# A change to a kernel

A Trainium2 kernel in raw Bass. Each change is traced through the code before it is run; then its result is given, and at the end why.

## The inputs

From the reference program:

~~~python
D_MODEL = 1024
BATCH = 1
SEQ = 256
DEPTH = 2
N_MIXERS = 2
D_FF = 4 * D_MODEL
RMS_EPS = 1e-6
NEG_INF = -1e30
GDN_HEADS = D_MODEL // 128
GDN_DK = 128
GDN_DV = 128
GDN_CONV = 5
GDN_CHUNK = 64
GDN_QKV = GDN_HEADS * (2 * GDN_DK + GDN_DV)
GDN_IN = GDN_QKV + GDN_HEADS * GDN_DV + 4 * GDN_HEADS
DSWA_CONFIGS = ((128, 1), (512, 4), (2048, 16))
DSWA_HEADS_PER_GROUP = 6
DSWA_HEAD_DIM = 64
DSWA_HEADS = len(DSWA_CONFIGS) * DSWA_HEADS_PER_GROUP
DSWA_WIDTH = DSWA_HEADS * DSWA_HEAD_DIM
REL_BUCKETS = 32
REL_MAX_DIST = 1024
N_LAYERS_A = (DEPTH + 1) // 2
N_LAYERS_B = DEPTH // 2
N_HEADS_MLA = 8
QK_NOPE = 64
QK_ROPE = 32
V_HEAD = 64
Q_RANK = 384
KV_RANK = 256
ROPE_THETA = 10000.0
Q_BLOCK = 128
MLA_WIDTH = N_HEADS_MLA * V_HEAD
POOL_WINDOWS = (2, 4, 8, 16)
POOL_GROUPS = 4
POOL_GROUP = 128
POOL_WIDTH = POOL_GROUPS * POOL_GROUP
POOL_OUT_GROUP = D_MODEL // POOL_GROUPS
CONV_HEADS = 8
CONV_HEAD_DIM = 64
CONV_WIDTH = CONV_HEADS * CONV_HEAD_DIM
CONV_K = 3
def setup_inputs(seed=0):
    out = dict(first_inputs(seed))
    for name, value in second_inputs(seed + 1).items():
        if name != "x":
            out[name + "_2"] = value
    return out
def setup_inputs(seed=0):
    import zlib
    import numpy as np
    out = dict(_drawn_inputs(seed))
    spreads = {}
    factors = {'rel_bias': 5.699,
     'gdn_norm_w': 3.651,
     'b_mod_2': 3.316,
     'b_gate_2': 8.0,
     'q_norm_g_2': 8.0,
     'w_uq_2': 2.718,
     'kv_norm_g_2': 8.0,
     'pool_scale_2': 5.067,
     'norm2_g_2': 3.663}
    for name, (base, spread) in spreads.items():
        noise = np.random.default_rng([zlib.crc32(name.encode()), seed]).standard_normal(out[name].shape)
        drawn = base * np.exp(spread * noise) if base else spread * noise
        out[name] = __import__('jax').numpy.asarray(drawn.astype(out[name].dtype))
    for name, factor in factors.items():
        out[name] = (out[name] * factor).astype(out[name].dtype)
    return out
~~~

## The kernel

This version passes the check below. Parts that the changes do not touch are left out, as marked.

~~~python
from contextlib import ExitStack
import math
import numpy as np
import concourse.bass as bass
from concourse import mybir
ALU = mybir.AluOpType
ACT = mybir.ActivationFunctionType
F32 = mybir.dt.float32
F32R = mybir.dt.float32r
I32 = mybir.dt.int32
U32 = mybir.dt.uint32
U8 = mybir.dt.uint8
AX = mybir.AxisListType.X
P = 128
D = 1024
KC = D // P
T = 256
TT = T // P
EPS = 1e-6
GH = 8
# ... lines 21 to 53 left out
U_QKV, U_Z, U_AB, U_GOUT = 0, 6, 8, 9
# ... lines 55 to 121 left out
def program(nc, A, out, stop=None):
    with ExitStack() as ctx:
        sb = lambda n, s, d=F32: ctx.enter_context(nc.sbuf_tensor(n, s, d))
        sems = {}
        def sem(n):
            if n not in sems:
                sems[n] = ctx.enter_context(nc.semaphore(n))
            return sems[n]
# ... lines 130 to 136 left out
        X = sb("x_resid", [P, TT, D])
        XN, XN_R = both("x_normed", [P, TT, D])
        HT, HT_R = both("h_featmajor", [P, KC, T])
# ... lines 140 to 145 left out
        nhalf = sb("neg_half", [P, 64])
        ar, ar_r = both("arena", [P, 20480])
# ... lines 148 to 152 left out
        ident, ones = base[:, 0:P], base[:, P:2 * P]
# ... lines 154 to 169 left out
        def bank(b, n=512):
            return PS[:, b, 0:n]
        def pair(b, w):
            return PS[:, b, :].rearrange("p (a w) -> p a w", w=w)
# ... lines 174 to 177 left out
        Z = c(TT, D)
# ... lines 179 to 181 left out
        NW = c(P)
# ... lines 183 to 189 left out
        RQV = c(TT, 16)
        DTB = c(16); ALOG = c(16)
        SPT = c(6, 32)
# ... lines 193 to 195 left out
        OA = Carve(top)
        O_ACC = OA(TT, GH, P)
        GJ = OA.at
        lanes = []
        for _ in range(2):
# ... lines 201 to 233 left out
        GR = c(D)
# ... lines 235 to 289 left out
        nlev_ = len(LEVELS)
        small_at = lambda l, i: XN[:, 0, (l * 4 + i) * P:(l * 4 + i + 1) * P].rearrange("p (h c) -> p h c", c=Q32)
        small = [dict(AN=small_at(l, 0), Tm=small_at(l, 1), U=small_at(l, 2), PP=small_at(l, 3)) for l in range(2)]
        quads = [slice(Q32 * b, Q32 * (b + 1)) for b in range(4)]
# ... lines 294 to 300 stand in the diff
        def full(eng, n, turns=0):
            eng.wait_ge(w_full[n % RING], (turns + (n // RING + 1)) * 16)
        def colof(name, i):
            return COLS[:, COL[name] + i:COL[name] + i + 1]
# ... lines 305 to 307 left out
        def _(sp):
# ... lines 309 to 321 left out
            for n, group in enumerate(ROWS):
                at = 0
                for name, cnt in group:
# ... lines 325 to 327 left out
                    sp.dma_start(XN[at:at + cnt, 1, n * P:(n + 1) * P],
# ... lines 329 to 340 left out
            sp.dma_start(NW, A["gdn_norm_w"].partition_broadcast(P)[:, 0]).then_inc(sem("gdn_in"), 16)
# ... lines 342 to 352 left out
            for u in range(2):
                load(U_GOUT + u, halves(A["gdn_w_out"][0], u))
# ... lines 355 to 424 left out
        def W(n, b, parts=P):
            a = SLOT // b
            return ring[n % RING][0:parts, 0:a * b].rearrange("p (a b) -> p a b", b=b)
# ... lines 428 to 433 left out
        def _(pe):
# ... lines 435 to 437 left out
            def used(ins, n):
                ins.then_inc(w_free[n % RING], 1)
# ... lines 440 to 484 left out
            def turn(ch):
                pe.wait_ge(sem("silu"), ch + 1)
                if ch >= 2:
                    if ch - 2 < 16:
                        pe.wait_ge(sem("sq_done"), ch - 1)
                    if ch - 2 >= GH:
                        pe.wait_ge(sem("tok_done"), ch - 1 - GH)
# ... lines 492 to 501 left out
            def gate_step(it, k):
# ... lines 503 to 505 left out
                ins = mm(bank(3), HT[:, k, t * P:(t + 1) * P], W(U_Z + u, 512)[:, k, :],
                         start=k == 0, stop=k == KC - 1, skip_group_check=True)
                if k == KC - 1:
                    if t == 0:
                        ins.then_inc(sem("tok_mm"), 1)
                    else:
                        used(ins, U_Z + u)
            full(pe, U_AB)
            for t in range(TT):
                for k in range(KC):
                    ins = mm(PS[:, 6, t * 32:(t + 1) * 32], HT[:, k, t * P:(t + 1) * P],
                             ring[U_AB % RING][:, k * 32:(k + 1) * 32], start=k == 0, stop=k == KC - 1)
            used(ins, U_AB)
            pe.wait_ge(sem("gs_ready"), 1)
            for g in range(4):
                if g >= 2:
                    pe.wait_ge(sem("knt_done"), g - 1)
                for hh in range(2):
                    for t in range(TT):
                        ins = nc.tensor.transpose(pair(4 + g % 2, P)[:, hh * 2 + t], KN[:, 2 * g + hh, t, :], ident)
# ... lines 526 to 536 left out
            for it in range(4):
                d, hg = it // 2, (it % 2) * 4
                fst, snd = (0, 1) if d == 0 else (1, 0)
                if it >= 1:
                    pe.wait_ge(sem("core_done"), it)
                    pe.wait_ge(sem("z_act"), it)
                for l in range(2):
# ... lines 544 to 546 left out
                    for h in range(4):
                        g = d * 8 + hg + h
                        mm(pair(4 * l + 1, P)[:, h], BT[:, l, g:g + 1].to_broadcast([P, P]), ident, start=True, stop=True)
# ... lines 550 to 576 left out
                for q in range(NSMALL, nlev):
# ... lines 578 to 598 left out
                    if q < nlev - 1:
                        gate_step(it, 5)
                        for l in range(2):
                            pe.wait_ge(sem("t_grown"), (it * 5 + q) * 2 + l + 1)
                            for h in range(4):
                                ins = nc.tensor.transpose(pair(4 * l + 2, P)[:, h], lanes[l]["Tm"][:, h], ident)
# ... lines 605 to 612 left out
                pe.wait_ge(sem("kdec"), it + 1)
                for h in range(4):
                    ins = mm(pair(7, P)[:, h], lanes[fst]["Tm"][:, h], VN[:, h], start=True, stop=True)
                ins.then_inc(sem("tail_mm"), 1)
# ... lines 617 to 622 stand in the diff
                    ins = mm(pair(1, P)[:, h], KQT[:, hg + h, 1, snd * P:(snd + 1) * P], SST[:, h], start=True, stop=True)
                ins.then_inc(sem("tail_mm"), 1)
                gate_step(it, 7)
                pe.wait_ge(sem("r1_ready"), 2 * it + 2)
                for h in range(4):
                    ins = mm(pair(6, P)[:, h], lanes[snd]["U"][:, h], R1[:, h], start=True, stop=True)
                ins.then_inc(sem("tail_mm"), 1)
                pe.wait_ge(sem("vn_out"), 2 * it + 2)
# ... lines 631 to 641 stand in the diff
                full(pe, n, turns)
                cnt = lhs.shape[1]
                order = [(kk, b) for b in range(4) for kk in range(cnt)]
                for kk, b in order:
                    t, h = b // 2, b % 2
                    ins = mm(bank(b), lhs[:, kk, t * P:(t + 1) * P], W(n, D)[:, kk, h * 512:(h + 1) * 512],
                             start=first and kk == 0, stop=last and kk == cnt - 1, skip_group_check=True)
# ... lines 649 to 656 stand in the diff
                def parts(i, hf):
                    h = 2 * i + hf
                    pe.wait_ge(sem("w_lo"), 32 * l + h + 1)
                    return WH[h % 4], ring_r[mlp_unit(l, i) % RING][:, hf * HALF:(hf + 1) * HALF]
                def three(o, xh, xl, wh, wl, start, stop):
                    mm(o, xh, wh, start=start, stop=False, skip_group_check=True)
                    mm(o, xl, wh, start=False, stop=False, skip_group_check=True)
                    return mm(o, xh, wl, start=False, stop=stop, skip_group_check=True)
                def up(u, t, b):
# ... lines 666 to 668 left out
                    ts = slice(t * P, (t + 1) * P)
                    for hf in range(2):
                        wh, wl = parts(i, hf)
                        for kk in range(4):
                            k = 4 * hf + kk
                            if u == 0:
                                pe.wait_ge(sem("ht_ready"), 24 * l + 8 + 8 * t + k + 1)
                            c = slice(kk * 512, (kk + 1) * 512)
                            ins = three(bank(b), HTH_R[:, k, ts], HT_R[:, k, ts], wh[:, c], wl[:, c], k == 0, k == KC - 1)
# ... lines 678 to 681 left out
                    else:
                        used(ins, mlp_unit(l, i))
                def down(u, first, last, m=None):
# ... lines 685 to 691 left out
                    for b, k in order:
# ... lines 693 to 696 left out
                        c = slice((k % 2) * D + h * 512, (k % 2) * D + (h + 1) * 512)
                        ts = slice(t * P, (t + 1) * P)
                        ins = three(bank(b), MTH_R[:, k, ts], MT_R[:, k, ts], wh[:, c], wl[:, c], first and k == 0, last and k == 3)
# ... lines 700 to 705 left out
                    used(ins, mlp_unit(l, i))
                def turn(u):
# ... lines 708 to 710 left out
                    for t in range(TT):
                        for cc in range(4):
                            ins = nc.tensor.transpose(pair(6 + cc // 2, P)[:, (cc % 2) * 2 + t], RL[u % 2][:, t, cc * P:(cc + 1) * P], ident)
# ... lines 714 to 742 left out
            def chunk(n):
                u = dswa_unit(n // 3)
                if n % 3 == 0:
                    full(pe, u)
                if n >= 4:
                    pe.wait_ge(sem("chunk_out"), n - 3 + 24)
                for k in range(KC):
                    ins = mm(bank(n % 4, T), W(u, SCOLS)[:, k, (n % 3) * P:(n % 3 + 1) * P], HT[:, k, :],
                             start=k == 0, stop=k == KC - 1)
                if n % 3 == 2:
                    used(ins, u)
                else:
                    ins.then_inc(sem("chunk_mm"), 1)
            def values(g, t):
                n = dswa_unit(6 + g)
                if t == 0:
                    full(pe, n)
                if g == 0:
                    pe.wait_ge(sem("chunk_out"), 17 + t + 24)
                else:
                    pe.wait_ge(sem("tok_out"), 2 * (g - 1) + t + 1 + 4)
                for k in range(KC):
                    ins = mm(bank(t, SCOLS), HT[:, k, :].rearrange("p (m s) -> p s m", s=2)[:, t], W(n, SCOLS)[:, k, :],
# ... lines 766 to 793 left out
            def weighted(j):
                lo, c = 64 * (j % 2), j // 2
                if j % 2 == 0:
                    if j >= 2:
                        pe.wait_ge(sem("s_o_out"), j)
                    pe.wait_ge(sem("tok_out"), 6 + 4)
# ... lines 800 to 802 left out
                for s in range(TT):
                    mm(pair(4, T)[lo:lo + 64, 0], vals(0, s), pt[:, 0, s * T:(s + 1) * T], start=s == 0, stop=s == 1,
                       skip_group_check=True)
# ... lines 806 to 848 left out
            pe.wait_ge(sem("tok_out"), 6 + 4)
# ... lines 850 to 872 left out
            with pe.Fori(0, NL) as L:
# ... lines 874 to 1047 left out
                with pe.Fori(0, NE) as e:
# ... lines 1049 to 1053 left out
                    for m in range(2):
                        if m == 1:
                            pe.wait_ge(sem("he_ready"), ev + 1)
                        for u in range(2):
                            full(pe, v + 2 * m + u, te)
                            for kk in range(4):
                                for j in range(4):
                                    ins = mm(PS[32 * j:32 * j + 32, 4 + m, 0:T], XGE[:, 4 * u + kk, :],
                                             W(v + 2 * m + u, D)[:, kk, j * T:(j + 1) * T],
                                             start=u == 0 and kk == 0, stop=u == 1 and kk == 3, tile_position=(0, 32 * j),
                                             skip_group_check=True)
# ... lines 1065 to 1092 left out
        def _(dve):
            v = nc.vector
            settle = v.drain
            def bc(ap, n):
                return ap.unsqueeze(2).to_broadcast([ap.shape[0], ap.shape[1], n])
            def bm(ap, n):
                return ap.unsqueeze(1).to_broadcast([ap.shape[0], n, ap.shape[1]])
            def mean_square(r, meanwhile=None):
# ... lines 1101 to 1103 left out
                v.tensor_scalar(var[:, 1:2], ssq[:, 1:2], 1.0 / D, EPS, ALU.mult, ALU.add).then_inc(sem("var1"), 1)
# ... lines 1105 to 1107 left out
            def norm(r, j, scale, shift=None, meanwhile=None):
                mean_square(r, meanwhile)
                v.tensor_scalar(XN[:, 1, :], X[:, 1, :], rstd[:, 1:2], None, ALU.mult).then_inc(sem("xn1"), 1)
# ... lines 1111 to 1125 left out
            def norm_split(r, s, scale):
                mean_square(r, lambda: split_rest(s, 0, scale))
                v.tensor_scalar(XN[:, 1, :], X[:, 1, :], rstd[:, 1:2], None, ALU.mult).then_inc(sem("xn1"), 1)
                split_rest(s, 1, scale)
            def residual(n, complete):
                dve.wait_ge(sem("half_mm"), n)
                for b in range(4):
# ... lines 1133 to 1137 left out
                    ins = v.tensor_tensor(xs, bank(b), xs, ALU.add)
                ins.then_inc(sem("x_ready"), 1)
            def low(l, i):
                for hf in range(2):
                    h, slot, at = 2 * i + hf, mlp_unit(l, i) % RING, slice(hf * HALF, (hf + 1) * HALF)
# ... lines 1143 to 1145 left out
            def mod_unit(g):
                n, m = MOD_UNITS[g], g // 2
                acc = MA[m % 2][:, (g % 2) * 512:(g % 2 + 1) * 512]
                full(dve, n)
                if m >= 2:
                    dve.wait_ge(sem("mod_mm"), m - 1)
                for k in range(KC):
                    w = W(n, 512)[:, k, :]
                    if k == 0:
                        ins = v.tensor_scalar(acc, w, CACT[:, 0:1], None, ALU.mult)
                    else:
                        settle()
                        ins = v.scalar_tensor_tensor(acc, w, CACT[:, k:k + 1], acc, ALU.mult, ALU.add)
                ins.then_inc(w_free[n % RING], 1)
            def mod_sum(m, b=6):
                dve.wait_ge(sem("mod_mm"), m + 1)
                for i in range(2):
                    v.tensor_reduce(MSUM[:, 4 * i:4 * i + 4], pair(b + i, P), AX, ALU.add)
                settle()
                v.tensor_tensor(MODC[:].rearrange("p l c -> p (l c)")[:, 8 * m:8 * m + 8], MSUM,
                                PMC[:, PM_AT["b_mod_2"] + 8 * m:PM_AT["b_mod_2"] + 8 * m + 8], ALU.add).then_inc(sem("mod_out"), 1)
# ... lines 1167 to 1171 left out
            def conv(ch):
# ... lines 1173 to 1180 left out
                for k in range(1, 5):
                    settle()
                    ins = v.scalar_tensor_tensor(y, x[:, k:k + T], tap(k), y, ALU.mult, ALU.add)
                ins.then_inc(sem("conv_out"), 1)
            def to_tokens(ch):
                dve.wait_ge(sem("turned"), ch + 1)
                dst = KN[:, ch - GH] if ch < 2 * GH else V[:, ch - 2 * GH]
                v.tensor_copy(dst, pair(4 + ch % 2, P)[:, 0:2]).then_inc(sem("tok_done"), 1)
            for ch in range(24):
                conv(ch)
                if ch - 3 >= GH:
# ... lines 1192 to 1206 left out
            v.tensor_scalar(KRD, ANG, 1.0 / TWO_PI, BIG, ALU.mult, ALU.add)
# ... lines 1208 to 1210 left out
            for cst in (c1, c2_, c3):
                v.scalar_tensor_tensor(ANG, KRD, -cst, ANG, ALU.mult, ALU.add)
                settle()
            v.tensor_scalar(COS, ANG, math.pi / 2, None, ALU.add)
# ... lines 1215 to 1217 left out
            v.scalar_tensor_tensor(COS, KRD, -TWO_PI, COS, ALU.mult, ALU.add)
# ... lines 1219 to 1224 left out
            s2 = [SPT[:, i, :].rearrange("p (t c) -> p t c", c=16) for i in range(6)]
            v.tensor_tensor(s2[0], ab[:, :, 0:16], bm(DTB, 2), ALU.add)
            settle()
            v.scalar_tensor_tensor(s2[1], s2[0], -1.0, s2[0], ALU.mult, ALU.min).then_inc(sem("decay_in"), 1)
            dve.wait_ge(sem("sq_done"), 16)
            v.tensor_scalar(RQK, RQK, 1e-6, None, ALU.add).then_inc(sem("gdn_ms"), 1)
            dve.wait_ge(sem("gdn_rs"), 1)
            for t in range(TT):
                ins = v.tensor_tensor(KN[:, :, t, :], KN[:, :, t, :], bc(RQV[:, t, 8:16], P), ALU.mult)
            ins.then_inc(sem("gs_ready"), 1)
            dve.wait_ge(sem("decay_out"), 1)
            v.scalar_tensor_tensor(s2[5], s2[0], 0.0, s2[3], ALU.max, ALU.add)
            v.tensor_scalar(s2[4], s2[4], 1.0, None, ALU.add)
            settle()
            v.reciprocal(BT, s2[4])
            v.scalar_tensor_tensor(GS, s2[5], -1.0, bm(ALOG, 2), ALU.mult, ALU.mult)
            settle()
            v.tensor_copy(TOT[:, 0, 0, 0:1], GS[:, 0, 0:1]).then_inc(sem("gs_ready"), 1)
            dve.wait_ge(sem("knt_mm"), 4 + 1)
            flat = lambda a: a.rearrange("p a b c -> p (a b c)")
            v.tensor_copy(flat(GC), PS[:, 7, 0:32])
# ... lines 1246 to 1251 stand in the diff
                d, hg = it // 2, (it % 2) * 4
                fst, snd = (0, 1) if d == 0 else (1, 0)
                hs = slice(hg, hg + 4)
                for l in range(2):
                    dve.wait_ge(sem("core_setup"), 2 * it + l + 1)
                    for h in range(4):
                        ins = v.scalar_tensor_tensor(lanes[l]["DT"][:, h], pair(4 * l, P)[:, h], GC[:, d, l, hg + h:hg + h + 1],
                                                     NEGM[:, d, :], ALU.subtract, ALU.add)
                    ins.then_inc(sem("dt_in"), 1)
                for l in range(2):
                    v.tensor_copy(small[l]["U"], bm(EYE32, 4))
                for l in range(2):
# ... lines 1264 to 1275 left out
                    v.copy_predicated(sm["U"], bm(masks32[:, 1 - d, 0], 4), sm["AN"])
                    settle()
                    v.transpose(sm["Tm"].rearrange("p h c -> p (h c)"), sm["U"].rearrange("p h c -> p (h c)")).then_inc(sem("t_ready"), 1)
                v.tensor_tensor(R1, V[:, hs, fst, :], bc(BT[:, fst, d * 8 + hg:d * 8 + hg + 4], P), ALU.mult).then_inc(sem("r1_ready"), 1)
                for q in range(NSMALL):
                    for l in range(2):
                        sm = small[l]
                        dve.wait_ge(sem("q_mm"), (it * 5 + q) * 2 + l + 1)
                        v.copy_predicated(sm["Tm"], bm(masks32[:, d, q + 1], 4),
# ... lines 1285 to 1287 left out
                settle()
                dve.wait_ge(sem("cleared"), it + 1)
                for l in range(2):
                    for r in quads:
# ... lines 1292 to 1300 stand in the diff
                v.tensor_tensor(lanes[fst]["Tm"], KN[:, hs, fst, :], bc(KD_S[:, d, fst, hs], P), ALU.mult).then_inc(sem("kdec"), 1)
                dve.wait_ge(sem("tail_mm"), 6 * it + 3)
                o = O_ACC[:, fst, hs]
                if d == 0:
                    v.tensor_copy(o, pair(2, P))
                else:
                    v.tensor_tensor(o, pair(2, P), o, ALU.add)
                dve.wait_ge(sem("tail_mm"), 6 * it + 4)
                eg = bc(EG[:, d, snd, hs], P)
# ... lines 1310 to 1313 left out
                v.tensor_tensor(R1, R1, bc(BT[:, snd, d * 8 + hg:d * 8 + hg + 4], P), ALU.mult).then_inc(sem("r1_ready"), 1)
# ... lines 1315 to 1318 left out
                o = O_ACC[:, snd, hs]
                if d == 0:
                    v.tensor_tensor(o, pair(7, P), qs, ALU.add).then_inc(sem("core_done"), 1)
                else:
                    v.tensor_tensor(qs, pair(7, P), qs, ALU.add)
# ... lines 1324 to 1357 stand in the diff
            if stop == "gdn":
                return
            def mlp(l):
                def hidden_low(u):
# ... lines 1362 to 1385 left out
            v.tensor_tensor(RV[0:SH, 0:512], PS[0:SH, 6, :], RMK[0:SH, 0:512], ALU.add)
            v.tensor_tensor(RV[0:SH, 512:NREL], PS[0:SH, 7, 0:T], RMK[0:SH, 512:NREL], ALU.add).then_inc(sem("rel_vec"), 1)
            def values(g, t):
# ... lines 1389 to 1392 left out
                v.tensor_copy(SV[:, t, g * SCOLS:(g + 1) * SCOLS], bank(t, SCOLS)).then_inc(sem("tok_out"), 1)
            def biased(j):
# ... lines 1395 to 1398 left out
                for t in range(TT):
                    v.tensor_tensor_reduce(out=SP_[:, j % 2, t, :], in0=bank(6 + t), in1=TZ[:, j % 2, t, :], scale=1.0, scalar=-3e38,
                                           op0=ALU.add, op1=ALU.max, accum_out=MX[:, j % 2, t:t + 1])
# ... lines 1402 to 1491 left out
            with dve.Fori(0, NL) as L:
# ... lines 1493 to 1510 left out
                for t in range(TT):
# ... lines 1512 to 1515 left out
                    v.tensor_copy(CQ[:, t, 0:QR], bank(t, QR)).then_inc(sem("cq_out"), 1)
                for t in range(TT):
# ... lines 1518 to 1521 left out
                    v.tensor_copy(CQ[:, t, QR:QKW], bank(2 + t, KVR)).then_inc(sem("cq_out"), 1)
# ... lines 1523 to 1526 left out
                v.tensor_scalar(VAR2[:, 2:4], SS2[:, 2:4], 1.0 / KVR, EPS, ALU.mult, ALU.add).then_inc(sem("var2"), 1)
# ... lines 1528 to 1566 left out
                def merge(s):
# ... lines 1568 to 1572 left out
                    else:
                        v.tensor_tensor(MTMP, y, sg, ALU.mult)
                        settle()
                        v.tensor_tensor(mg, mg, MTMP, ALU.add).then_inc(sem("merge"), 1)
                for h in range(MH + 1):
                    if h < MH:
                        dve.wait_ge(sem("scores_mm"), L * 8 + h + 1 + NTRI)
                        v.tensor_reduce(MNM[:, h, :], pair(h % 2, T), AX, ALU.max, negate=True).then_inc(sem("row_max"), 1)
# ... lines 1581 to 1604 left out
                v.tensor_reduce(RM, PS[:, 4, 0:TT * NE].rearrange("p (t e) -> p t e", e=NE), AX, ALU.max, negate=True).then_inc(sem("rm"), 1)
# ... lines 1606 to 1636 left out
                for dc in range(1, KC, 2):
                    dve.wait_ge(sem("xg_mm"), L * 8 + dc + 1)
                    v.tensor_scalar(XG[:, dc, :], bank(dc % 4), SCL[:, dc:dc + 1], BIA[:, dc:dc + 1],
                                    ALU.mult, ALU.add).then_inc(sem("xg_out1"), 1)
                settle()
                with dve.Fori(0, NE) as e:
# ... lines 1643 to 1654 left out
                    v.tensor_tensor(HE, bank(5, T), SILG, ALU.mult).then_inc(sem("he_ready"), 1)
                    dve.wait_ge(sem("expert_done"), ev + 1)
                    for u in range(2):
# ... lines 1658 to 1661 left out
                        v.tensor_copy(YS[:, u, :], bank((7, 4)[u])).then_inc(sem("ys_out"), 1)
# ... lines 1663 to 1669 left out
        def _(act):
            a = nc.scalar
            settle = a.drain
            def mean_square(r, x_count):
                if x_count is not None:
                    act.wait_ge(sem("x_half"), x_count)
                a.activation(XN[:, 0, :], X[:, 0, :], ACT.Square, accum_out=ssq[:, 0:1])
                settle()
                a.activation(var[:, 0:1], ssq[:, 0:1], ACT.Identity, scale=1.0 / D, bias=eps[:]).then_inc(sem("var0"), 1)
            def norm_split(r, s, x_count, scale):
                mean_square(r, x_count)
                act.wait_ge(sem("rstd_ready"), r * 2 + 1)
                a.activation(XN[:, 0, :], X[:, 0, :], ACT.Copy, scale=rstd[:, 0:1]).then_inc(sem("xn0"), 1)
# ... lines 1683 to 1687 left out
            def norm(r, j, x_count, scale, shift=None):
                mean_square(r, x_count)
                act.wait_ge(sem("rstd_ready"), r * 2 + 1)
                a.activation(XN[:, 0, :], X[:, 0, :], ACT.Copy, scale=rstd[:, 0:1]).then_inc(sem("xn0"), 1)
                act.wait_ge(sem("ht_psum"), j + 1)
                for dc in range(4):
                    src = pair(4 + dc // 2, T)[:, dc % 2]
                    a.activation(HT[:, dc, :], src, ACT.Identity, scale=scale(dc),
                                 bias=0.0 if shift is None else shift(dc)).then_inc(sem("ht_ready"), 1)
            def high(l, i):
                full(act, mlp_unit(l, i))
                for hf in range(2):
# ... lines 1700 to 1704 left out
                    a.copy(WH[h % 4], ring[mlp_unit(l, i) % RING][:, hf * HALF:(hf + 1) * HALF]).then_inc(sem("hi"), 1)
            act.wait_ge(sem("cols_psum"), 1)
            for n, group in enumerate(ROWS):
                cnt = sum(x for _, x in group)
                a.copy(COLS[:, n * P:n * P + cnt], PS[:, 3, n * P:n * P + cnt]).then_inc(sem("cols_ready"), 1)
            settle()
            a.activation(CACT[:], COLS[:, COL["c_2"]:COL["c_2"] + 8], ACT.Silu).then_inc(sem("cact"), 1)
# ... lines 1712 to 1714 left out
            def conv_in(ch):
# ... lines 1716 to 1718 left out
                a.copy(CP[:, ch % 3, 2:2 + T], bank(ch % 4, T)).then_inc(sem("chunk_out"), 1)
            def silu(ch):
                act.wait_ge(sem("conv_out"), ch + 1)
                dst = KQT[:, ch, 1, :] if ch < GH else KQT[:, ch - GH, 0, :] if ch < 2 * GH else CV[:, ch % 3, :]
                a.activation(dst, CV[:, ch % 3, :], ACT.Silu).then_inc(sem("silu"), 1)
            def squares(ch):
                if ch < GH:
                    act.wait_ge(sem("turned"), ch + 1)
                else:
                    act.wait_ge(sem("tok_done"), ch - GH + 1)
                for t in range(TT):
                    src = pair(4 + ch % 2, P)[:, t] if ch < GH else KN[:, ch - GH, t, :]
                    a.activation(JUNK, src, ACT.Square, accum_out=RQK[:, t, ch:ch + 1])
                    settle()
                a.copy(ajunk[:], RQK[:, 1, ch:ch + 1]).then_inc(sem("sq_done"), 1)
# ... lines 1734 to 1742 left out
            s2 = [SPT[:, i, :].rearrange("p (t c) -> p t c", c=16) for i in range(6)]
            a.activation(s2[2], s2[1], ACT.Exp)
            a.activation(s2[4], PS[:, 6, 0:64].rearrange("p (t c) -> p t c", c=32)[:, :, 16:32], ACT.Exp, scale=-1.0)
            a.activation(ALOG, ALOG, ACT.Exp)
            settle()
            a.activation(s2[3], s2[2], ACT.Ln, bias=1.0).then_inc(sem("decay_out"), 1)
            for g in range(4):
                act.wait_ge(sem("knt_mm"), g + 1)
                a.copy(KQT[:, 2 * g:2 * g + 2, 0, :], pair(4 + g % 2, T)).then_inc(sem("knt_done"), 1)
# ... lines 1752 to 1754 left out
            for it in range(4):
                for l in range(2):
                    act.wait_ge(sem("dt_in"), 2 * it + l + 1)
                    a.activation(lanes[l]["DT"], lanes[l]["DT"], ACT.Exp).then_inc(sem("dt_out"), 1)
                for q in range(NSMALL):
# ... lines 1760 to 1765 stand in the diff
                    for r in quads:
                        a.copy(lanes[l]["U"][r, :, r], small[l]["U"][r])
                for l in range(2):
                    act.wait_ge(sem("p_mm"), (it * nlev_ + NSMALL) * 2 + l + 1)
                    a.copy(lanes[l]["DT"], pair(4 * l, P)).then_inc(sem("p_out"), 1)
                for l in range(2):
                    act.wait_ge(sem("t_turned"), 2 * it + l + 1)
                    a.copy(lanes[l]["U"], pair(4 * l + 2, P)).then_inc(sem("u_grown"), 1)
                for l in range(2):
                    act.wait_ge(sem("p_mm"), (it * nlev_ + NSMALL + 1) * 2 + l + 1)
                    a.copy(lanes[l]["DT"], pair(4 * l, P)).then_inc(sem("p_out"), 1)
                for i in range(2):
                    act.wait_ge(sem("tail_mm"), 6 * it + (1, 5)[i])
                    a.copy(VN, pair(6, P)).then_inc(sem("vn_out"), 1)
# ... lines 1780 to 1785 stand in the diff
                else:
# ... lines 1787 to 1802 stand in the diff
                return
            def mlp(l):
                def relu(u, t):
                    if t == 0:
                        act.wait_ge(sem("up_mm"), NU * l + u + 1)
# ... lines 1808 to 1811 left out
                    a.activation(RL[u % 2][:, t, :], bank(u if u < 2 and t == 0 else 4 + u if u < 2 else 4 + t),
                                 ACT.Relu).then_inc(sem("relu"), 1)
                def square(u):
# ... lines 1815 to 1818 left out
                    a.copy(MTH_R, MT).then_inc(sem("act_hi"), 1)
# ... lines 1820 to 1848 left out
            def chunk(n):
# ... lines 1850 to 1853 left out
                src = bank(n % 4, T)
# ... lines 1855 to 1858 left out
                else:
                    ins = a.copy(dst, src.rearrange("p (m s) -> p s m", s=TT))
# ... lines 1861 to 1868 left out
            def turned_p(j):
                act.wait_ge(sem("p_turned"), j + 1)
                a.copy(SPT2[:, j % 2, 0, :], bank(6))
                a.copy(SPT2[:, j % 2, 1, :], bank(7)).then_inc(sem("pt_out"), 1)
            def heads_out(i):
                act.wait_ge(sem("s_pv"), i + 1)
                for b, w in ((4, 2), (5, 1)):
                    o = bank(b)
# ... lines 1877 to 1879 left out
                    a.copy(dst, back).then_inc(sem("s_o_out"), 1)
# ... lines 1881 to 1908 left out
            with act.Fori(0, NL) as L:
# ... lines 1910 to 1917 left out
                a.copy(ajunk[:], SS2[:, 3:4]).then_inc(sem("sq2"), 1)
                for t in range(TT):
# ... lines 1920 to 1923 left out
                    ins = a.copy(PU[:, t, :], bank(4 + t))
                ins.then_inc(sem("pu_out"), 1)
                spent(act, u2 + V_CX, tu)
                for b in range(2):
                    ins = a.copy(CX[:, 2 * b:2 * b + 2, :], pair(6 + b, T))
# ... lines 1929 to 1932 left out
                for j in range(2):
                    act.wait_ge(sem("mix_mm"), L * 2 + j + 1)
                    a.copy(MIXT[:, 2 * j:2 * j + 2, :], pair(7, T)).then_inc(sem("mix_out"), 1)
                spent(act, u2 + V_UQ, tu)
                for b in range(4):
                    t, h = b // 2, b % 2
                    ins = a.activation(MQ[:, t, 4 * h:4 * h + 4, :].rearrange("p a b -> p (a b)"), bank(4 + b, 384), ACT.Copy, scale=DQK ** -0.5)
                ins.then_inc(sem("mq_raw"), 1)
                for b in range(4):
                    t, h = b // 2, b % 2
                    act.wait_ge(sem("mk_ready"), L * 4 + b + 1)
                    ins = a.copy(MV[:, t, 4 * h:4 * h + 4, :], pair(b, P)[:, :, NOPE:P])
                ins.then_inc(sem("mv_out"), 1)
                for g in range(0, 8, 2):
# ... lines 1947 to 1949 left out
                    a.copy(dst[0:DQK, 2 * gg:2 * gg + 2, :], pair(b, T)[0:DQK]).then_inc(sem("mqk_out"), 1)
# ... lines 1951 to 1959 left out
                for h in range(MH + 1):
# ... lines 1961 to 1968 left out
                    if h >= 1:
                        g = h - 1
                        act.wait_ge(sem("p_turned"), L * 8 + g + 1 + NTRI)
                        a.copy(MPT[g % 2], pair(2 + g % 2, T)).then_inc(sem("pt_out"), 1)
# ... lines 1973 to 1975 left out
                a.copy(OT[:, 0:2, :], pair(4, T)).then_inc(sem("ot_out"), 1)
# ... lines 1977 to 1979 left out
                a.copy(GR.rearrange("p (q k) -> p k q", k=KC), PS[:, 4:6, :].rearrange("p a (k q) -> p (a k) q", q=P)).then_inc(sem("gr_out"), 1)
# ... lines 1981 to 1985 left out
                a.copy(ajunk[:], RSM[:, 1:2]).then_inc(sem("aff_exp"), 1)
                act.wait_ge(sem("spread"), L * 2 + 2)
                a.copy(GR.rearrange("p (q k) -> p k q", k=KC), PS[:, 2:4, :].rearrange("p a (k q) -> p (a k) q", q=P)).then_inc(sem("gr_out"), 1)
                for dc in range(0, KC, 2):
                    act.wait_ge(sem("xg_mm"), L * 8 + dc + 1)
                    a.activation(XG[:, dc, :], bank(dc % 4), ACT.Identity, scale=SCL[:, dc:dc + 1], bias=BIA[:, dc:dc + 1]).then_inc(sem("xg_out0"), 1)
                with act.Fori(0, NE) as e:
# ... lines 1993 to 1997 left out
                    a.activation(SILG, bank(4, T), ACT.Silu).then_inc(sem("silg"), 1)
                    act.wait_ge(sem("s4_mm"), ev + 1 + 1)
                    act.wait_ge(sem("expert_done"), ev + 1)
                    a.copy(S4, PS[:, 6, T:2 * T]).then_inc(sem("s4_out"), 1)
                    act.wait_ge(sem("hte_mm"), ev + 1)
                    a.copy(HTE, pair(6, P)[:, 0:2]).then_inc(sem("hte_out"), 1)
            mean_square(9, 9)
        @block.gpsimd
        def _(pool):
# ... lines 2007 to 2011 left out
            g.memset(nhalf[:], -0.5)
            g.memset(eps[:], EPS)
            g.memset(CP[:, :, 258:260], 0.0).then_inc(sem("filled"), 1)
            g.drain()
            def rsqrt(out, x, n):
                return g.tensor_tensor(out, x, nhalf[:, 0:n], ALU.pow)
            def norm(r):
                for t in range(TT):
                    pool.wait_ge(sem(f"var{t}"), r + 1)
                    rsqrt(rstd[:, t:t + 1], var[:, t:t + 1], 1).then_inc(sem("rstd_ready"), 1)
            norm(0)
            pool.wait_ge(sem("gdn_ms"), 1)
            rsqrt(RQV.rearrange("p a b -> p (a b)"), RQK.rearrange("p a b -> p (a b)"), 32).then_inc(sem("gdn_rs"), 1)
            for it in range(4):
                if it == 0:
                    pool.wait_ge(sem("decay_in"), 1 + 1)
                else:
                    pool.wait_ge(sem("core_done"), it)
                for l in range(2):
# ... lines 2031 to 2038 stand in the diff
            if stop == "mlp0":
                return
            norm(2)
            norm(3)
# ... lines 2043 to 2045 left out
            with pool.Fori(0, NL) as L:
                norm(L * 2 + 5)
                pool.wait_ge(sem("var2"), L + 1)
                rsqrt(RS2, VAR2, 4).then_inc(sem("rs2"), 1)
# ... lines 2050 to 2055 left out
def kernel(**inputs):
# ... lines 2057 to 2063 left out
    out = nc.dram_tensor("out_x", (1, T, D), F32, kind="ExternalOutput").ap()
# ... lines 2065 to 2067 left out
~~~

## The check

Each version is built for the chip and then run in the instruction-level simulator with its race detector on. The run must end, and the outputs must be finite and agree with the reference within bounds. A version can fail by a data race, a semaphore race, a deadlock, NaN or inf, wrong values, a read of memory that it has not written, or a refusal by the build. The simulator fills memory that was never written with NaN and refuses most reads of bytes that still belong to an earlier tile.

## Change 1, to the kernel above

~~~diff
--- before.py
+++ after.py
@@ -294,7 +294,9 @@
         ajunk = sb("act_junk", [P, 1])
         eps = sb("eps", [P, 1])
         JUNK = lanes[0]["DT"][:, 0]
-        GJUNK = ar[:, GJ:GJ + 2048]
+        GJUNK = ar[:, GJ:GJ + 1024].rearrange("p (t h e) -> p t h e", t=TT, e=P)
+        YA = XN[:, 1, :].rearrange("p (t n) -> p t n", t=TT)
+        YB = XN[:, 0, :].rearrange("p (t n) -> p t n", t=TT)
         MSTAGE = ar[:, GJ + 512:GJ + 512 + NMASK]
         w_full = [sem(f"w_full{i}") for i in range(RING)]
         w_free = [sem(f"w_free{i}") for i in range(RING)]
@@ -617,6 +619,12 @@
                 for h in range(4):
                     ins = mm(pair(2, P)[:, h], lanes[fst]["KD"][:, h, 1], VN[:, h], start=True, stop=True)
                 ins.then_inc(sem("tail_mm"), 1)
+                if it == 3:
+                    for t in range(TT):
+                        pe.wait_ge(sem("y_ready"), t + 1)
+                        for dc in range(4):
+                            ins = nc.tensor.transpose(pair(4 + t, P)[:, dc], YA[:, t, dc * P:(dc + 1) * P], ident)
+                    ins.then_inc(sem("y_turned"), 1)
                 pe.wait_ge(sem("s_out"), it + 1)
                 for h in range(4):
                     mm(pair(0, P)[:, h], KQT[:, hg + h, 0, snd * P:(snd + 1) * P], SST[:, h], start=True, stop=True)
@@ -631,11 +639,22 @@
                 for h in range(4):
                     ins = mm(pair(7, P)[:, h], lanes[snd]["KD"][:, h, 1], VN[:, h], start=True, stop=True)
                 ins.then_inc(sem("tail_mm"), 1)
-            pe.wait_ge(sem("z_act"), 4)
+            full(pe, U_GOUT)
+            pe.wait_ge(sem("y_back"), 2)
+            for b in range(4):
+                t, h = b // 2, b % 2
+                if b == 1:
+                    pe.wait_ge(sem("core_done"), 4)
+                if b == 3:
+                    pe.wait_ge(sem("z_act"), 6)
+                for kk in range(4):
+                    ins = mm(bank(b), Z[:, t, kk * P:(kk + 1) * P], W(U_GOUT, D)[:, kk, h * 512:(h + 1) * 512],
+                             start=kk == 0, stop=False, skip_group_check=True)
+            used(ins, U_GOUT)
             for t in range(TT):
-                pe.wait_ge(sem("y_ready"), t + 1)
-                for dc in range(KC):
-                    ins = nc.tensor.transpose(pair(3 + dc // 2, P)[:, (dc % 2) * 2 + t], XN[:, t, dc * P:(dc + 1) * P], ident)
+                pe.wait_ge(sem("y_ready"), 2 + t + 1)
+                for dc in range(4):
+                    ins = nc.tensor.transpose(pair(4 + t, P)[:, dc], YB[:, t, dc * P:(dc + 1) * P], ident)
             ins.then_inc(sem("y_turned"), 1)
             pe.wait_ge(sem("y_back"), 4)
             def rows_product(n, turns, lhs, first, last):
@@ -649,8 +668,7 @@
                     if last and (kk, b) == (cnt - 1, 1):
                         ins.then_inc(sem("half_mm"), 1)
                 used(ins, n)
-            for u in range(2):
-                rows_product(U_GOUT + u, 0, HT[:, 4 * u:4 * u + 4, :], u == 0, u == 1)
+            rows_product(U_GOUT + 1, 0, HT[:, 4:8, :], False, True)
             if stop == "gdn":
                 return
             def mlp(l, k_norm):
@@ -1246,6 +1264,33 @@
             settle()
             v.tensor_tensor(flat(KD_S), PS[:, 7, 32:64], flat(GC), ALU.subtract).then_inc(sem("decay_in"), 1)
             dve.wait_ge(sem("decay_out"), 1 + 1)
+            by_head = lambda a: a.rearrange("p (t h) -> p t h", h=GH)
+            rq, so, pw, fac = (by_head(SPT[:, i, 0:16]) for i in range(4))
+            def norm_sums(u, scratch):
+                hs4 = slice(4 * u, 4 * u + 4)
+                o = O_ACC[:, :, hs4]
+                v.tensor_tensor(scratch, o, o, ALU.mult)
+                v.tensor_scalar(rq[:, :, hs4], RQV[:, :, hs4], P ** -0.5, None, ALU.mult)
+                settle()
+                v.tensor_reduce(so[:, :, hs4], scratch, AX, ALU.add)
+                for _ in range(2):
+                    settle()
+                    v.tensor_tensor(so[:, :, hs4], so[:, :, hs4], rq[:, :, hs4], ALU.mult)
+                settle()
+                v.tensor_scalar(so[:, :, hs4], so[:, :, hs4], 1.0 / P, EPS, ALU.mult, ALU.add).then_inc(sem("gdn_ms"), 1)
+            def gated(u, y):
+                hs4 = slice(4 * u, 4 * u + 4)
+                for t in range(TT):
+                    dve.wait_ge(sem("z_act"), 3 * u + 3 + t + 1)
+                    z = Z[:, t, u * 512:(u + 1) * 512].rearrange("p (a b) -> p a b", b=P)
+                    v.tensor_tensor(z, z, bm(NW, 4), ALU.mult)
+                dve.wait_ge(sem("gdn_rs"), 1 + u + 1)
+                v.tensor_tensor(fac[:, :, hs4], pw[:, :, hs4], rq[:, :, hs4], ALU.mult)
+                settle()
+                for t in range(TT):
+                    v.tensor_tensor(y[:, t].rearrange("p (h e) -> p h e", e=P), O_ACC[:, t, hs4], bc(fac[:, t, hs4], P), ALU.mult)
+                    settle()
+                    v.tensor_tensor(y[:, t], y[:, t], Z[:, t, u * 512:(u + 1) * 512], ALU.mult).then_inc(sem("y_ready"), 1)
             masks = marks[:, 0:2 * 7 * P].rearrange("p (w s i) -> p w s i", w=2, s=7)
             masks32 = marks[:, 2 * 7 * P:NMASK].rearrange("p (w s i) -> p w s i", w=2, s=NSMALL + 1)
             for it in range(4):
@@ -1292,9 +1337,13 @@
                         ins = v.tensor_copy(lanes[l]["Tm"][r, :, r], small[l]["Tm"][r])
                     ins.then_inc(sem("expanded"), 1)
                 settle()
+                if it == 3:
+                    norm_sums(0, YA.rearrange("p t (h e) -> p t h e", e=P))
                 for l in range(2):
                     dve.wait_ge(sem("q_mm"), (it * 5 + NSMALL) * 2 + l + 1)
                     v.copy_predicated(lanes[l]["Tm"], bm(masks[:, d, NSMALL + 1], 4), pair(4 * l + 1, P)).then_inc(sem("t_grown"), 1)
+                if it == 3:
+                    gated(0, YA)
                 for l in range(2):
                     dve.wait_ge(sem("r_mm"), it * 2 + l + 1)
                     v.copy_predicated(lanes[l]["U"], bm(masks[:, 1 - d, nlev_], 4), pair(4 * l + 2, P)).then_inc(sem("u_grown"), 1)
@@ -1324,34 +1373,10 @@
                     settle()
                     v.tensor_tensor(o, o, qs, ALU.add).then_inc(sem("core_done"), 1)
             settle()
-            oa = O_ACC.rearrange("p t h e -> p (t h e)")
-            v.tensor_tensor(GJUNK, oa, oa, ALU.mult)
-            settle()
-            rq, so, pw, fac = s2[0].rearrange("p a b -> p (a b)"), s2[1].rearrange("p a b -> p (a b)"), SPT[:, 2, :], SPT[:, 3, :]
-            v.tensor_reduce(so[:, 0:16], GJUNK.rearrange("p (a e) -> p a e", e=P), AX, ALU.add)
-            v.tensor_scalar(rq[:, 0:16].rearrange("p (t h) -> p t h", h=8), RQV[:, :, 0:8], P ** -0.5, None, ALU.mult)
-            settle()
-            v.tensor_tensor(so[:, 0:16], so[:, 0:16], rq[:, 0:16], ALU.mult)
-            settle()
-            v.tensor_tensor(so[:, 0:16], so[:, 0:16], rq[:, 0:16], ALU.mult)
-            settle()
-            v.tensor_scalar(so[:, 0:16], so[:, 0:16], 1.0 / P, EPS, ALU.mult, ALU.add).then_inc(sem("gdn_ms"), 1)
-            for u in range(2):
-                for t in range(TT):
-                    dve.wait_ge(sem("z_act"), 4 + 2 * u + t + 1)
-                    z = Z[:, t, u * 512:(u + 1) * 512].rearrange("p (a b) -> p a b", b=P)
-                    v.tensor_tensor(z, z, bm(NW, 4), ALU.mult).then_inc(sem("tok_out"), 1)
-            dve.wait_ge(sem("gdn_rs"), 1 + 1)
-            v.tensor_tensor(fac[:, 0:16], pw[:, 0:16], rq[:, 0:16], ALU.mult)
-            settle()
-            for t in range(TT):
-                y = XN[:, t, :].rearrange("p (h e) -> p h e", e=P)
-                v.tensor_tensor(y, O_ACC[:, t], bc(fac[:, t * 8:(t + 1) * 8], P), ALU.mult)
-                settle()
-                v.tensor_tensor(XN[:, t, :], XN[:, t, :], Z[:, t, :], ALU.mult).then_inc(sem("y_ready"), 1)
-            dve.wait_ge(sem("y_turned"), 1)
-            for i in (2, 3):
-                v.tensor_copy(HT[:, 2 * i:2 * i + 2, :], pair(3 + i, T)).then_inc(sem("y_back"), 1)
+            norm_sums(1, GJUNK)
+            gated(1, YB)
+            dve.wait_ge(sem("y_turned"), 2)
+            v.tensor_copy(HT[:, 4:8, P:T], pair(5, P)).then_inc(sem("y_back"), 1)
             low(0, 0)
             low(0, 1)
             residual(1, lambda: spent(dve, U_GOUT + 1))
@@ -1760,6 +1785,10 @@
                     for l in range(2):
                         act.wait_ge(sem("p_mm"), (it * nlev_ + q) * 2 + l + 1)
                         a.copy(small[l]["PP"].rearrange("p h c -> p (h c)"), PS[:, 4 * l, 0:P]).then_inc(sem("p_out"), 1)
+                if it == 3:
+                    for t in range(TT):
+                        z = Z[:, t, 0:512]
+                        a.activation(z, z, ACT.Silu).then_inc(sem("z_act"), 1)
                 act.wait_ge(sem("cleared"), it + 1)
                 for l in range(2):
                     act.wait_ge(sem("u_grown"), (it * nlev_ + NSMALL - 1) * 2 + l + 1)
@@ -1780,6 +1809,10 @@
                     if i == 0:
                         act.wait_ge(sem("tail_mm"), 6 * it + 2)
                         a.copy(SST, pair(7, P)).then_inc(sem("s_out"), 1)
+                        if it == 3:
+                            act.wait_ge(sem("y_turned"), 1)
+                            for t2 in range(TT):
+                                a.copy(Z[:, t2, 0:512], bank(4 + t2)).then_inc(sem("y_back"), 1)
                 u, t = it // 2, it % 2
                 if t == 0:
                     act.wait_ge(sem("tok_mm"), u + 1)
@@ -1787,16 +1820,14 @@
                     spent(act, U_Z + u)
                 a.copy(Z[:, t, u * 512:(u + 1) * 512], bank(3)).then_inc(sem("z_act"), 1)
             settle()
-            for u in range(2):
-                for t in range(TT):
-                    z = Z[:, t, u * 512:(u + 1) * 512]
-                    a.activation(z, z, ACT.Silu).then_inc(sem("z_act"), 1)
+            for t in range(TT):
+                z = Z[:, t, 512:1024]
+                a.activation(z, z, ACT.Silu).then_inc(sem("z_act"), 1)
             act.wait_ge(sem("angle_in"), 1)
             a.activation(SIN, ANG, ACT.Sin)
             a.activation(COS, COS, ACT.Sin).then_inc(sem("angle_out"), 1)
-            act.wait_ge(sem("y_turned"), 1)
-            for i in (0, 1):
-                a.copy(HT[:, 2 * i:2 * i + 2, :], pair(3 + i, T)).then_inc(sem("y_back"), 1)
+            act.wait_ge(sem("y_turned"), 2)
+            a.copy(HT[:, 4:8, 0:P], pair(4, P)).then_inc(sem("y_back"), 1)
             high(0, 0)
             high(0, 1)
             if stop == "gdn":
@@ -2031,8 +2062,10 @@
                     g.memset(lanes[l]["Tm"], 0.0)
                     ins = g.memset(lanes[l]["U"], 0.0)
                 ins.then_inc(sem("cleared"), 1)
-            pool.wait_ge(sem("gdn_ms"), 1 + 1)
-            rsqrt(SPT[:, 2, 0:16], SPT[:, 1, 0:16], 16).then_inc(sem("gdn_rs"), 1)
+            for u in range(2):
+                pool.wait_ge(sem("gdn_ms"), 1 + u + 1)
+                four = lambda a: a.rearrange("p (t h) -> p t h", t=TT)[:, :, 4 * u:4 * u + 4]
+                g.tensor_tensor(four(SPT[:, 2, 0:16]), four(SPT[:, 1, 0:16]), four(nhalf[:, 0:16]), ALU.pow).then_inc(sem("gdn_rs"), 1)
             if stop == "gdn":
                 return
             norm(1)
~~~

### Trace

1. Inventory, in diff order.
 - Names: GJUNK shrinks from 2048 to 1024 columns at GJ. YA is XN[:,1,:] and YB is XN[:,0,:], each viewed as [P,2,512].
 - PE, it==3: waits on `y_ready`, transposes YA into banks 4 and 5, increments `y_turned`.
 - PE after the loop: the first half of the GDN output product, U_GOUT, reads Z[:,t,0:512] into banks 0 to 3. Then YB is transposed into banks 4 and 5. `rows_product` runs for U_GOUT+1 only.
 - DVE: `norm_sums` and `gated` on SPT, RQV, O_ACC, Z, with `gdn_ms`, `gdn_rs`, `z_act`, `y_ready`. Both run for u=0 inside it==3 and for u=1 after the loop. The old block, including four `tok_out` increments, goes.
 - ACT: Silu of Z's first half moves into it==3. Banks 4 and 5 are copied into Z with `y_back`, and the later HT copies are reshaped.
 - Pool: two pow steps, `gdn_ms` 2 and 3, `gdn_rs` 2 and 3.

2. Is O_ACC for heads 0-3 final when `norm_sums(0, ...)` runs? `d, hg = it // 2, (it % 2) * 4` gives it=0 (0,0), it=1 (0,4), it=2 (1,0), it=3 (1,4). Heads 0-3 get their last add at it=2, on the same engine, and it=3 executes `settle()` before the call. Final.

3. Does scratch YA hit `small`? `small_at` covers XN[:,0] columns (l*4+i)*128, so 0 to 1023 of row 0 only. YA is row 1, so they are disjoint. YB is row 0 but is written only after `core_done` 4, behind the last tail product. By then PE's and ACT's reads of `small` in it=3 precede the products on which DVE waited. No overlap in time.

4. SPT slices 0 to 3 held the decay values. ACT reads slices 1 and 2 before `decay_out` 1, and DVE reads slices 0 and 3 just after that, into `s2[5]`. `norm_sums(0)` comes much later, with settles between. Each view (t h) with h=8 and hs4 of width 4 has shape [P,2,4]. `four` on Pool has the same shape, is in SBUF, and nhalf is 64 wide. Legal, since GpSimd touches no PSUM here.

5. `z_act` values: gate copies at it=0,1,2 make 3. The Silu pair at it=3 makes 4 and 5, the it=3 gate copy makes 6, and the last Silu pair makes 7 and 8. `gated(0)` waits for 4 and 5 (3*0+3+t+1), and `gated(1)` for 7 and 8. PE's it=3 wait for 3 still means the it=2 copy. `pe.wait_ge(sem("z_act"), 6)` before bank 3 means its last copy. These agree.

6. `gdn_ms`: 1 from the q/k sums, then 2 and 3. Pool waits `1 + u + 1` = 2, 3. `gdn_rs` reaches 2 and 3, and `gated` waits `1 + u + 1`. Pool reaches the first wait after its it=3 clear, which DVE has already waited for. No cycle there.

7. Can it==3 block? PE waits `y_ready` 1 and 2, which DVE issues before its `r_mm` copies. Those need Silu (ACT, before its own `cleared` wait) and Pool. ACT releases `s_out` before waiting `y_turned` 1, and PE increments `y_turned` before waiting `s_out`. PE needs no `y_back` until after the loop. It can proceed.

8. PSUM banks 4 and 5 in it==3: bank 5 was last read by DVE's `copy_predicated(..., pair(4 * l + 1, P))`, ahead of `gated(0)` and so ahead of `y_ready`. Bank 4 was last read by ACT's `a.copy(lanes[l]["DT"], pair(4 * l, P))`, finished before the tail products that use its results. Printed tail products use banks 6, 7, 2, 0, 1, 6, 7. The Trainium skill's PSUM page says two engines on one bank and quadrant collide; the semaphores keep them apart here.

9. After the loop, banks 0 to 3: is bank 0 free at b=0, before `core_done` 4? The second `r1_ready` of it=3 was awaited by PE before its bank 6 product, and the R1 chain is the consumer of the state product in bank 0. The exact read is in left-out lines. Bank 1 waits `core_done` 4. Bank 2 was read by DVE after tail_mm 21, ahead of that `r1_ready`. Bank 3 waits `z_act` 6.

10. Layout: transposed block dc of token tile t lands in columns dc*128 of bank 4+t, is copied to Z[:,t,0:512], and is read as `Z[:, t, kk * P:(kk + 1) * P]`. Features 0-511 pair with U_GOUT. The second half goes to HT[:,4:8,0:128] from bank 4 and to HT[:,4:8,128:256] from bank 5. Start on the first half and stop on the second keep one group per bank. `y_back` reaches 2 from ACT, then 4 from ACT and DVE. Values are right so far.

11. Removed block, its increments: the old loop ended with
`v.tensor_tensor(z, z, bm(NW, 4), ALU.mult).then_inc(sem("tok_out"), 1)`
run for u=0,1 and t=0,1, so four increments. In `gated` the same multiply is
`v.tensor_tensor(z, z, bm(NW, 4), ALU.mult)`
with no increment. Who still counts those four?

12. Waits left unchanged, on PE: `pe.wait_ge(sem("tok_out"), 2 * (g - 1) + t + 1 + 4)` in `values`, and `pe.wait_ge(sem("tok_out"), 6 + 4)` in `weighted` and after it. The producer is DVE's `v.tensor_copy(SV[:, t, ...], bank(t, SCOLS)).then_inc(sem("tok_out"), 1)`, once per (g, t), six in all. With the old code the count after g=0,t=0 was 4+1 = 5, exactly what g=1,t=0 demands. The offset is therefore precisely the four removed increments.

13. Run it now. PE `values(0,0)` and `values(0,1)` wait on `chunk_out` (17+t+24) and pass. DVE copies both, so `tok_out` = 2. PE `values(1,0)` waits for 2*0+0+1+4 = 5. DVE's next copy needs PE's bank 0 product for g=1, which sits behind that wait. The count stays at 2 and PE stops for good.

14. Could a left-out line supply four more? If one ran before the values in the passing code, the old count at g=1,t=0 would have exceeded 5, and the wait would not have guarded bank 0. The matching `+ 24` on `chunk_out` for 24 conv chunks shows the same exact counting. No hunk of the diff adds a `tok_out` increment.

15. Weighing: steps 2 to 10 found no earlier fault on printed lines; bank 0 at b=0 is the only place resting partly on unseen lines. The stall of step 13 is certain on every schedule, in the sliding-window attention after the GDN mixer and its MLP. The forecast is that the run never ends, with PE waiting on `tok_out`.

Verdict before the run: it deadlocks (chance of passing: 4 in 100).

### Result

The version deadlocked.

~~~text
DeadlockException: Deadlock detected!
simulate(): machine quiescent with 45 timeline(s) still parked — deadlock:
  core 0 I-182: parked on SemWait { wait: SyncWait { sync_type: semaphore, id: 106, ant_name: Some("w_free0"), wait_mode: sem_ge_imm, wait_value: Some(9), wait_reg: None }, receive_overhead_ns: 0 }
  core 0 I-3709: parked on SemWait { wait: SyncWait { sync_type: semaphore, id: 170, ant_name: Some("tok_out"), wait_mode: sem_ge_imm, wait_value: Some(5), wait_reg: None }, receive_overhead_ns: 29 }
  core 0 I-7226: parked on SemWait { wait: SyncWait { sync_type: semaphore, id: 150, ant_name: Some("tok_mm"), wait_mode: sem_ge_imm, wait_value: Some(4), wait_reg: None }, receive_overhead_ns: 7 }
[cut]
~~~

## Trying a fix

Steps 11 to 13 found this fault. I-3709, parked on `tok_out` at 5, is the wait of `values(1,0)`, whose `+ 4` counts the removed increments. Restoring them in `gated` keeps every offset, including any that left-out lines likely hold. The message is cut.

~~~diff
--- before.py
+++ after.py
@@ -1284,5 +1284,5 @@
                     dve.wait_ge(sem("z_act"), 3 * u + 3 + t + 1)
                     z = Z[:, t, u * 512:(u + 1) * 512].rearrange("p (a b) -> p a b", b=P)
-                    v.tensor_tensor(z, z, bm(NW, 4), ALU.mult)
+                    v.tensor_tensor(z, z, bm(NW, 4), ALU.mult).then_inc(sem("tok_out"), 1)
                 dve.wait_ge(sem("gdn_rs"), 1 + u + 1)
                 v.tensor_tensor(fac[:, :, hs4], pw[:, :, hs4], rq[:, :, hs4], ALU.mult)
~~~

`gated` runs twice over two token tiles, so `tok_out` holds 4 before the values; the first copy makes 5 and the last 10, as the waits ask. The increments stay on DVE in program order, and no semaphore or space is added. The remaining risk is a wrong value or a later race that the stall hid. The run had already passed the rewritten GDN part, so that risk weighs little. Chance of passing: 88 in 100.

The patched version passed the check.

The run confirms that the four increments were what was missing; it was not run on a chip. The patch cures the fault and gives up nothing of the change. Dropping `+ 4` from the three printed `tok_out` waits is another place to mend; that left-out lines hold the offset too is a guess in the try. "The run had already passed the rewritten GDN part" holds for races and stalls, but not for wrong values: its outputs were never compared.

## Why change 1 failed

The rule that decides the case comes from the code: a constant offset in a wait stands for increments made before the ones the wait is for; once they are removed, the wait never ends unless other increments that do not depend on it make up the count. Before the change, the old block's four multiplies supplied that offset ahead of the value copies, all on DVE.

A chip would be harmed: the Trainium skill's page on hangs names unsatisfiable semaphore waits as a usual cause (not run).

The trace in hindsight. The forecast was right, and steps 11 to 13 decided it. Step 8 is false in "Printed tail products use banks 6, 7, 2, 0, 1, 6, 7": the printed products use 7, 2, 0, 1, 6 and 7. The first product on bank 6 is left out and only inferred from ACT's `a.copy(VN, pair(6, P))`. Step 8's bank 4 ordering and step 9's bank 0 reader also rest on left-out lines, so step 15 is false in calling bank 0 at b=0 "the only place resting partly on unseen lines". The patched version keeps those accesses and passed the check, which settles these doubts for the simulator, not for the chip.

To carry over. When a change moves or rewrites a block, list every `then_inc` in the removed lines and find each wait elsewhere whose count includes them, as the `+ 4` does here.
